# A change to a kernel

A Trainium2 kernel in Tile for eight cores. Each change is traced through the code before it is run; then its result is given, and at the end why.

## The inputs

From the reference program:

~~~python
D_MODEL = 1024
BATCH = 1
SEQ = 1024
DEPTH = 1
N_META = 16
RMS_EPS = 1e-6
MASK_VALUE = -1e30
LB_FLOOR = 1e-30
S5_WIDTH = D_MODEL // 4
S5_GROUP_CH = 16
S5_GROUPS = S5_WIDTH // S5_GROUP_CH
S5_STATE = 64
S5_DT_MIN = 1e-3
S5_DT_MAX = 1e-1
HGRN_WIDTH = D_MODEL // 4
HGRN_HEADS = 4
HGRN_HEAD_DIM = HGRN_WIDTH // HGRN_HEADS
HGRN_CHUNK = 64
ATTN_WIDTH = D_MODEL // 2
ATTN_HEADS = 4
ATTN_V_DIM = ATTN_WIDTH // ATTN_HEADS
ATTN_QK_DIM = ATTN_V_DIM // 2
ATTN_BLOCK = 128
ROPE_THETA = 10000.0
MIX_WIDTH = S5_WIDTH + HGRN_WIDTH + ATTN_WIDTH
IN_SECTION_WIDTHS = (S5_WIDTH, HGRN_WIDTH, HGRN_WIDTH, HGRN_WIDTH, HGRN_WIDTH, ATTN_WIDTH, ATTN_WIDTH, ATTN_WIDTH)
IN_WIDTH = sum(IN_SECTION_WIDTHS)
MOE_GROUPS = 4
MOE_EXPERTS_PER_GROUP = 4
MOE_EXPERTS = MOE_GROUPS * MOE_EXPERTS_PER_GROUP
MOE_TOP_K = 2
MOE_FF = 512
kernel_name = 'hymba_s5_hgrn2_diffattn_hmoe'
~~~

The reference program's inputs, by name, type and shape, before any split over the cores:

~~~text
x: bfloat16 [1, 1024, 1024]
meta_tokens: bfloat16 [16, 1024]
norm_mix_g: bfloat16 [1, 1024]
w_in: bfloat16 [1, 1024, 2816]
s5_lambda_re: bfloat16 [1, 16, 64]
s5_lambda_im: bfloat16 [1, 16, 64]
s5_log_dt: bfloat16 [1, 16]
s5_b_re: bfloat16 [1, 16, 64, 16]
s5_b_im: bfloat16 [1, 16, 64, 16]
s5_c_re: bfloat16 [1, 16, 16, 64]
s5_c_im: bfloat16 [1, 16, 16, 64]
s5_d: bfloat16 [1, 256]
s5_w_glu: bfloat16 [1, 256, 512]
hgrn_lower_bounds: bfloat16 [1, 256]
hgrn_norm_g: bfloat16 [1, 64]
diff_lambda_q1: bfloat16 [1, 64]
diff_lambda_k1: bfloat16 [1, 64]
diff_lambda_q2: bfloat16 [1, 64]
diff_lambda_k2: bfloat16 [1, 64]
diff_subln_g: bfloat16 [1, 128]
w_out: bfloat16 [1, 1024, 1024]
norm_ffn_g: bfloat16 [1, 1024]
moe_w_group: bfloat16 [1, 1024, 4]
moe_b_group: bfloat16 [1, 4]
moe_w_expert: bfloat16 [1, 1024, 16]
moe_b_expert: bfloat16 [1, 16]
moe_w_gate: bfloat16 [1, 16, 1024, 512]
moe_w_up: bfloat16 [1, 16, 1024, 512]
moe_w_down: bfloat16 [1, 16, 512, 1024]
final_norm_g: bfloat16 [1024]
~~~

## The kernel

This version passes the check below. Parts that the changes do not touch are left out, as marked.

~~~python
import numpy as np
import concourse.bass as bass
import concourse.tile as tile
from concourse import mybir
from concourse.kernels.custom_comms.operand import get_peer_info
from concourse.libnrt import ArmIdentity
F32 = mybir.dt.float32
I32 = mybir.dt.int32
BF = mybir.dt.bfloat16
F32R = mybir.dt.float32r
ALU = mybir.AluOpType
AF = mybir.ActivationFunctionType
AX = mybir.AxisListType
L = 1040
NM = 16
T = 1024
D = 1024
KT = 8
CAP = 48
SC = 208
NC5 = L // SC
EPS = 1e-6
GROUP = [list(range(8))]
CORE_AT = {(a.node_id_4, a.logical): a.pa for a in (ArmIdentity(k, n=512) for k in range(512))}
def input_shard_spec():
    c8 = ("core_a", "core_b", "hbm")
    return {
        "s5_lambda_re": (None, c8, None),
        "s5_lambda_im": (None, c8, None),
# ... lines 30 to 38 left out
    }
def _bf16(a):
    import ml_dtypes
    return np.asarray(a, np.float32).astype(ml_dtypes.bfloat16)
def _rope_tables():
    inv = (1.0 / (np.float32(10000.0) ** (np.arange(0, 64, 2, dtype=np.float32) / np.float32(64)))).astype(np.float32)
    ang = (np.arange(L, dtype=np.float32)[:, None] * inv[None, :]).astype(np.float32)
    c = np.cos(ang.astype(np.float64)).astype(np.float32).T
    s = np.sin(ang.astype(np.float64)).astype(np.float32).T
    cos = np.tile(c, (4, 1))
    sin = np.concatenate([-s, s, -s, s], 0)
    return np.ascontiguousarray(cos), np.ascontiguousarray(sin)
def _level_masks():
    s = np.arange(128)[:, None]
    t = np.arange(128)[None, :]
    out = [((s // 16 == t // 16) & (s <= t)).astype(np.float32)]
    for w in (16, 32, 64):
        out.append(((s // (2 * w) == t // (2 * w)) & ((s // w) % 2 == 0) & ((t // w) % 2 == 1)).astype(np.float32))
    return np.stack(out, 1)
def kernel(tc, ins, outs):
    nc = tc.nc
    pe, dve, act, pool, sp = nc.tensor, nc.vector, nc.scalar, nc.gpsimd, nc.sync
    out = outs[0]
    def const(arr, name):
        return nc.inline_tensor(np.ascontiguousarray(arr), name=name)
    idx = np.arange(128)
    c_ident = const(np.eye(128, dtype=np.float32), "c_ident")
    cosn, sinn = _rope_tables()
    c_cos = const(cosn, "c_cos")
    c_sin = const(sinn, "c_sin")
    dst = np.arange(128)
    pm = np.zeros((128, 128), np.float32)
    pm[dst ^ 32, dst] = 1.0
    c_perm = const(pm, "c_perm")
    c_lev = const(_level_masks(), "c_lev")
    c_time = const(np.tile(np.append(np.arange(SC + 1), 0.5).astype(np.float32)[None], (128, 1)), "c_time")
    negT = np.where(idx[:, None] > idx[None, :], -1e30, 0.0)
    c_neg = const(_bf16(np.stack([negT, negT.T], 1)), "c_neg")
    c_tri = const(_bf16((idx[:, None] < idx[None, :]).astype(np.float32)), "c_tri")
    c_iota = const(np.tile(np.arange(CAP, dtype=np.float32)[None], (128, 1)), "c_iota")
    from contextlib import ExitStack
    es = ExitStack()
    with es:
        pid = nc.partition_id()
        half = pid // 2
        MP = es.enter_context(tc.sbuf_pool(name="main", bufs=1, side="left"))
        recv = MP.tile([128, 8, 129], F32, name="recv")
        recv1 = MP.tile([128, 8, 128], F32, name="recv1")
        ident = MP.tile([128, 128], F32, name="ident")
        identb = MP.tile([128, 128], BF, name="identb")
        rq = MP.tile([128, 2, 16], F32, name="rq")
        KP = es.enter_context(tc.sbuf_pool(name="tk1", bufs=1, side="left"))
        mixes = ExitStack()
        es.enter_context(mixes)
        P = mixes.enter_context(tc.sbuf_pool(name="mix", bufs=1, side="left"))
        wk = P
# ... lines 95 to 98 left out
        PS = es.enter_context(tc.psum_pool(name="ps", bufs=1))
        def psum(name="ps", shape=(128, 512), dt=F32, tag="pa"):
            return PS.tile(list(shape), dt, tag=tag, bufs={"pa": 3, "pb": 3, "pv": 2}[tag], name=name)
        def sb(shape, dt=F32, name=None):
            return P.tile(list(shape), dt, name=name)
        def xs(shape, dt=F32, name=None):
            return xs_pool.tile(list(shape), dt, name=name)
        def rsqrt(x):
            m = x.shape[-1]
            y, t = rq[:, 0, 0:m], rq[:, 1, 0:m]
            dve.tensor_scalar(t.bitcast(I32), x.bitcast(I32), 1, None, ALU.arith_shift_right)
            dve.tensor_scalar(y.bitcast(I32), t.bitcast(I32), -1.0, 1597463007.0, ALU.mult, ALU.add)
            for i in range(3):
                dve.tensor_tensor(t, y, y, ALU.mult)
                dve.scalar_tensor_tensor(t, t, -0.5, x, ALU.mult, ALU.mult)
                dve.scalar_tensor_tensor(x if i == 2 else y, t, 1.5, y, ALU.add, ALU.mult)
        xt = []
        for b in range(8):
            if b % 2 == 0:
                tt = xs_pool.tile([128, 2, L], BF, name=f"xt{b}", tag=f"xt{b}", bufs=1)
            t = tt[:, b % 2, 0:D]
            (sp if b % 2 == 0 else act).dma_start(out=t, in_=ins["x"][0, b * 128:(b + 1) * 128, :])
            xt.append(t)
            if b == 1:
                act.dma_start(out=ident[:], in_=c_ident[:, :])
                gmix = sb([128, KT], BF, "gmix")
                sp.dma_start(out=gmix[:], in_=ins["norm_mix_g"][0, :].rearrange("(k p) -> p k", p=128))
        xm = xs([16, D], BF, "xm")
        sp.dma_start(out=xm[:], in_=ins["meta_tokens"][:, :])
# ... lines 128 to 135 left out
        ]
        gbc = lambda n: gmix[:].unsqueeze(2).to_broadcast([128, KT, n])
        wFl = xs([128, KT, 224], BF, "wFl")
        wFh, wTh = wF, wT
        wTl = xs([128, KT, 224], BF, "wTl")
        def fold(eng, w, wh, wl, o, n):
            wp = xs_pool.tile([128, KT, 224], F32, name="wp", bufs=1)
            eng.tensor_tensor(wp[:, :, 0:n], w[:, :, o:o + n], gbc(n), ALU.mult)
            act.copy(wh[:, :, o:o + n], wp[:, :, 0:n])
            dve.tensor_tensor(wl[:, :, o:o + n], wp[:, :, 0:n], wh[:, :, o:o + n], ALU.subtract)
        for (w, o, src, n) in cols:
            pool.dma_start(out=w[:, :, o:o + n], in_=win[0, :, bass.ds(src, n)].rearrange("(k p) c -> p k c", p=128))
        rcos = sb([128, SC + 2], F32, "rcos")
        rsin = sb([128, SC + 2], F32, "rsin")
        neg = sb([128, 2, 128], BF, "neg")
        lev = sb([128, 4, 128], F32, "lev")
        perm = xs([128, 128], F32, "perm")
        magc = sb([128, 1], F32, "magc")
        bs = sb([96, 256], BF, "bs")
        cT = sb([128, 2, 32], F32, "cT")
        dskf = sb([32, 1], F32, "dskf")
        xT = xs([128, KT, L], BF, "xT")
        ss = sb([128, 9], F32, "ss")
        rstd = sb([128, 9], F32, "rstd")
        rbc = xs([128, L], F32, "rbc")
        Sr = sb([128, L], F32, "Sr")
        Si = sb([128, L], F32, "Si")
        junk, junk2 = Sr, Si
        dve.memset(ss[:], 1.0)
        act.activation(junk[0:16, 0:D], xm[:], AF.Square, accum_out=ss[0:16, 8:9])
        def sumsq(bs_):
            for b in bs_:
                if b in (1, 4, 6):
                    act.activation(junk[:, 0:D], xt[b], AF.Square, accum_out=ss[:, b:b + 1])
                else:
                    dve.scalar_tensor_tensor(junk2[:, 0:D], xt[b], 1.0, xt[b], ALU.mult, ALU.mult, accum_out=ss[:, b:b + 1])
        sumsq([0, 1])
        for hf in range(2):
            for k2 in range(4):
                pt = psum(dt=BF, shape=(128, 2, 512), name="ptx", tag=("pa", "pv", "pa")[(4 * hf + k2) % 3])
                for kk in range(2):
                    for b in range(4):
                        pe.transpose(pt[:, kk, b * 128:(b + 1) * 128], xt[4 * hf + b][:, (2 * k2 + kk) * 128:(2 * k2 + kk + 1) * 128], identb[:])
                cs = slice(16 + 512 * hf, 528 + 512 * hf)
                (act.copy if k2 % 2 else dve.tensor_copy)(xT[:, 2 * k2:2 * k2 + 2, cs], pt[:])
            if hf == 0:
                pt = psum(dt=BF, shape=(128, 1024), name="ptm")
# ... lines 183 to 191 left out
        CH = [(0, 16), (16, 512), (528, 512)]
        def proj_feat(off, m, tag):
            out_ = []
            for (o, n) in CH:
                ps = psum(name="pf", tag=tag)
                i = 0
                for k in range(KT):
                    for w in (wFh, wFl):
                        pe.matmul(ps[0:m, 0:n], w[:, k, off:off + m], xT[:, k, o:o + n], start=(i == 0), stop=(i == 15))
                        i += 1
                out_.append((ps, o, n))
            return out_
# ... lines 204 to 207 left out
        zfm = sb([32, 16], F32, "zfm")
        vt = sb([128, 9, 258], BF, "vt")
        zit = sb([128, 9, 64], F32, "zit")
        send1 = sb([128, 8, 128], F32, "send1")
        send2a = sb([128, 8, 129], F32, "send2a")
        fB = proj_feat(128, 96, "pb")
        for i in range(2):
            psr = psum(name="psr", tag="pv")
            for b in range(4):
                pe.matmul(psr[:, b * 128:(b + 1) * 128], rstd[:, 4 * i + b:4 * i + b + 1].to_broadcast([128, 128]), ident[:], start=True, stop=True)
            act.copy(rbc[:, 16 + 512 * i:528 + 512 * i], psr[:])
        psm = psum(name="psm", tag="pv")
        pe.matmul(psm[:, 0:16], rstd[0:16, 8:9].to_broadcast([16, 128]), ident[0:16, 0:16], start=True, stop=True)
        act.copy(rbc[:, 0:16], psm[:, 0:16])
        def evac_b(ps, o, n):
            dve.tensor_tensor(uT[:, o:o + n], ps[0:32, 0:n], rbc[0:32, o:o + n], ALU.mult)
            act.copy(us[0:32, o:o + n], uT[:, o:o + n])
            act.copy(us[32:64, o:o + n], uT[:, o:o + n])
            pool.tensor_tensor(us[64:96, o:o + n], uT[:, o:o + n], us[0:32, o:o + n], ALU.subtract)
            if n == 16:
                dve.tensor_tensor(zfm[:], ps[64:96, 0:16], rbc[64:96, 0:16], ALU.mult)
            else:
                for jj in range(2):
                    j = (o - 16) // 256 + jj
                    cs = slice(jj * 256, jj * 256 + 256)
                    rs = slice(o + jj * 256, o + jj * 256 + 256)
                    dve.tensor_tensor(zq[32 * j:32 * j + 32, :], ps[32:64, cs], rbc[32:64, rs], ALU.mult)
                    dve.tensor_tensor(zf[32 * j:32 * j + 32, :], ps[64:96, cs], rbc[64:96, rs], ALU.mult)
        for (ps, o, n) in fB:
            evac_b(ps, o, n)
        timef = rcos
        sp.dma_start(out=lev[:], in_=c_lev[:, :, :])
        sp.dma_start(out=timef[:], in_=c_time[:, :])
        lam = spool.tile([128, 3], BF, name="lam")
        sp.dma_start(out=lam[:, 0:1], in_=ins["s5_lambda_re"][0].flatten().unsqueeze(1))
        sp.dma_start(out=lam[:, 1:2], in_=ins["s5_lambda_im"][0].flatten().unsqueeze(1))
        for g in range(2):
            sp.dma_start(out=lam[64 * g:64 * g + 64, 2:3], in_=ins["s5_log_dt"][0, g:g + 1].unsqueeze(1).to_broadcast([64, 1]))
        bmat = spool.tile([128, 2, 16], BF, name="bmat")
        sp.dma_start(out=bmat[:, 0, :], in_=ins["s5_b_re"][0].flatten_outer_dims())
        sp.dma_start(out=bmat[:, 1, :], in_=ins["s5_b_im"][0].flatten_outer_dims())
        cmat = spool.tile([32, 2, 64], BF, name="cmat")
        sp.dma_start(out=cmat[:, 0, :], in_=ins["s5_c_re"][0].flatten_outer_dims())
        sp.dma_start(out=cmat[:, 1, :], in_=ins["s5_c_im"][0].flatten_outer_dims())
        dsk = spool.tile([32, 1], BF, name="dsk")
        sp.dma_start(out=dsk[:], in_=ins["s5_d"][0, :].unsqueeze(1))
        v = spool.tile([128, 24], F32, name="v5")
        lamf = spool.tile([128, 3], F32, name="lamf")
        dve.tensor_copy(lamf[:], lam[:])
        LR, LI = lamf[:, 0:1], lamf[:, 1:2]
        c = lambda i: v[:, i:i + 1]
        act.activation(c(0), lamf[:, 2:3], AF.Exp)
        dve.tensor_tensor(c(1), LR, c(0), ALU.mult)
        dve.tensor_tensor(c(2), LI, c(0), ALU.mult)
        MAGIC = 12582912.0
        C1 = 6.28125
        C2 = float(2 * np.pi - 6.28125)
        def reduce_2pi(dst, phi, tmp):
            dve.tensor_scalar(tmp, phi, float(1.0 / (2 * np.pi)), MAGIC, ALU.mult, ALU.add)
            dve.tensor_scalar(tmp, tmp, -MAGIC, None, ALU.add)
            dve.scalar_tensor_tensor(dst, tmp, -C1, phi, ALU.mult, ALU.add)
            dve.scalar_tensor_tensor(dst, tmp, -C2, dst, ALU.mult, ALU.add)
# ... lines 270 to 306 left out
        bmf = spool.tile([128, 2, 16], F32, name="bmf")
        dve.tensor_copy(bmf[:], bmat[:])
        bb = spool.tile([128, 2, 32], F32, name="bb")
        dve.memset(bb[:], 0.0)
        tmp16 = spool.tile([128, 2, 16], F32, name="tmp16")
        dve.tensor_scalar(tmp16[:, 0, :], bmf[:, 1, :], c(16), None, ALU.mult)
        dve.tensor_scalar(tmp16[:, 1, :], bmf[:, 0, :], c(16), None, ALU.mult)
        for g in range(2):
            r = slice(64 * g, 64 * g + 64)
            q = slice(16 * g, 16 * g + 16)
            dve.scalar_tensor_tensor(bb[r, 0, q], bmf[r, 0, :], v[r, 15:16], tmp16[r, 0, :], ALU.mult, ALU.subtract)
            dve.scalar_tensor_tensor(bb[r, 1, q], bmf[r, 1, :], v[r, 15:16], tmp16[r, 1, :], ALU.mult, ALU.add)
        pst = psum(tag="pb")
        for i in range(2):
            pe.transpose(pst[0:32, i * 128:(i + 1) * 128], bb[:, i, :], ident[:])
        for r in (0, 64):
            act.copy(bs[r:r + 32, :], pst[0:32, 0:256])
        dve.tensor_tensor(bs[32:64, :], pst[0:32, 0:256], bs[0:32, :], ALU.subtract)
        cmf = spool.tile([32, 2, 64], F32, name="cmf")
        dve.tensor_copy(cmf[:, 0, :], cmat[:, 0, :])
        dve.tensor_scalar(cmf[:, 1, :], cmat[:, 1, :], -1.0, None, ALU.mult)
        dve.memset(cT[:], 0.0)
        pst = psum(tag="pb")
        for i in range(2):
            pe.transpose(pst[0:64, i * 32:(i + 1) * 32], cmf[:, i, :], ident[0:32, 0:32])
# ... lines 332 to 335 left out
        dve.tensor_copy(magc[:], mag)
        cosT = xs_pool.tile([128, L], F32, name="cosT", tag="xt0", bufs=1)
        sinT = xs_pool.tile([128, L], F32, name="sinT", tag="xt2", bufs=1)
        sp.dma_start(out=cosT[:], in_=c_cos[:, :])
        sp.dma_start(out=sinT[:], in_=c_sin[:, :])
        sp.dma_start(out=perm[:], in_=c_perm[:, :])
        sp.dma_start(out=neg[:], in_=c_neg[:, :, :])
        qs1 = sb([128, T], BF, "qs1")
        ks1 = sb([128, L], BF, "ks1")
        qs2 = sb([65, T], BF, "qs2")
        ks2 = sb([65, L], BF, "ks2")
        pool.memset(ks2[64:65, :], 1.0)
        def evac_a(ps, o, n):
            cs = slice(o, o + n)
            qkraw = xs_pool.tile([128, 512], F32, name="qkraw", bufs=2)
            qk2 = xs_pool.tile([128, 512], F32, name="qk2", bufs=1)
            ts = slice(0, n)
            dve.tensor_tensor(qkraw[:, ts], ps[:, 0:n], rbc[:, cs], ALU.mult)
            pp = psum(name="perm", tag="pv")
            pe.matmul(pp[:, 0:n], perm[:], qkraw[:, ts], start=True, stop=True)
            dve.tensor_tensor(qk2[:, ts], pp[:, 0:n], sinT[:, cs], ALU.mult)
            dve.tensor_tensor(qkraw[:, ts], qkraw[:, ts], cosT[:, cs], ALU.mult)
            dve.tensor_tensor(qkraw[:, ts], qkraw[:, ts], qk2[:, ts], ALU.add)
            if n > 16:
                qc = slice(o - 16, o - 16 + n)
                act.copy(qs1[0:64, qc], qkraw[0:64, ts])
                act.copy(qs2[0:64, qc], qkraw[0:64, ts])
                dve.tensor_tensor(qs1[64:128, qc], qkraw[0:64, ts], qs1[0:64, qc], ALU.subtract)
            act.copy(ks1[64:128, cs], qkraw[64:128, ts])
            act.copy(ks1[0:64, cs], qkraw[64:128, ts])
            dve.tensor_tensor(ks2[0:64, cs], qkraw[64:128, ts], ks1[64:128, cs], ALU.subtract)
        for (ps, o, n) in proj_feat(0, 128, "pa"):
            evac_a(ps, o, n)
        mx = wk.tile([128, 8, 4], F32, name="mx")
        dve.memset(mx[:], -1e38)
        for b in range(8):
            nk = 16 + 128 * (b + 1)
            pieces = [(o, min(512, nk - o)) for o in range(0, nk, 512)]
            for pi_, (o, n) in enumerate(pieces):
                ps = psum(name="pmx")
                dlo = nk - 128
                lastp = pi_ == len(pieces) - 1
                mlo, mhi = max(o, dlo), o + n
                has = mhi > mlo
                pe.matmul(ps[:, 0:n], qs1[:, 128 * b:128 * b + 128], ks1[:, o:o + n], start=True, stop=False)
                pe.matmul(ps[:, 0:n], qs1[0:64, 128 * b:128 * b + 128], ks2[0:64, o:o + n], start=False, stop=not has)
                if has:
                    pe.matmul(ps[:, mlo - o:mhi - o], identb[:], neg[:, 1, mlo - dlo:mhi - dlo], start=False, stop=True)
                dve.reduce_max(mx[:, b, pi_:pi_ + 1], ps[:, 0:n], AX.X)
        nmx = wk.tile([128, 8], F32, name="nmx")
        nmb = wk.tile([128, 8], BF, name="nmb")
        dve.reduce_max(nmx[:], mx[:], AX.X)
        dve.tensor_scalar(nmb[:], nmx[:], -1.0, None, ALU.mult)
        for i in range(2):
            ps = psum(name="pnm")
            for b in range(4):
                pe.matmul(ps[0:1, b * 128:(b + 1) * 128], nmb[:, 4 * i + b:4 * i + b + 1], identb[:], start=True, stop=True)
            act.copy(qs2[64:65, 512 * i:512 * i + 512], ps[0:1, :])
        pool.memset(vt[:, :, 128:129], 1.0)
        pool.memset(vt[:, :, 257:258], 0.0)
        for b in list(range(8)) + [8]:
            o, m = (16 + 128 * b, 128) if b < 8 else (0, 16)
            ps = psum(name="pt")
            i = 0
# ... lines 400 to 404 left out
            dve.scalar_tensor_tensor(vt[0:m, b, 129:257], ps[0:m, 0:128], rstd[0:m, b:b + 1], vt[0:m, b, 0:128], ALU.mult, ALU.subtract)
            act.activation(zit[0:m, b, :], ps[0:m, 128:192], AF.Copy, scale=rstd[0:m, b:b + 1])
            if b < 8:
                act.activation(send1[:, b, 96:128], ps[:, 192:224], AF.Copy, scale=rstd[:, b:b + 1])
        qh = wk.tile([128, 256], F32, name="qh")
        kh = wk.tile([128, 256], F32, name="kh")
        Fp = wk.tile([128, 256], F32, name="Fp")
        Bp = wk.tile([128, 256], F32, name="Bp")
        khm = wk.tile([32, 16], F32, name="khm")
        Fm = wk.tile([32, 16], F32, name="Fm")
        Bm = wk.tile([32, 16], F32, name="Bm")
        act.activation(qh[:], zq[:], AF.Tanh, scale=0.5)
        act.activation(Fp[:], zf[:], AF.Tanh, scale=0.5)
        act.activation(Fm[:], zfm[:], AF.Tanh, scale=0.5)
        dve.tensor_scalar(qh[:], qh[:], 0.5, 0.5, ALU.mult, ALU.add)
        pool.tensor_tensor(qh[:], qh[:], zq[:], ALU.mult)
        for f_, k_ in ((Fp, kh), (Fm, khm)):
            dve.tensor_scalar(k_[:], f_[:], -0.5, 0.5, ALU.mult, ALU.add)
            dve.tensor_scalar(f_[:], f_[:], 0.5, 0.5, ALU.mult, ALU.add)
            dve.tensor_scalar(f_[:], f_[:], 1e-30, None, ALU.add)
        pool.memset(Bp[:], 1.0)
        pool.memset(Bm[:], 1.0)
        def double(F, B, w, n, eng, last=False):
            Fv = F[:].rearrange("p (n two w) -> p n two w", two=2, w=w)
            Bv = B[:].rearrange("p (n two w) -> p n two w", two=2, w=w)
            m = n // (2 * w)
            pp = F.shape[0]
            eng.tensor_tensor(Bv[:, :, 0, :], Bv[:, :, 0, :], Fv[:, :, 1, w - 1:w].to_broadcast([pp, m, w]), ALU.mult)
            eng.tensor_tensor(Fv[:, :, 1, :], Fv[:, :, 1, :], Fv[:, :, 0, w - 1:w].to_broadcast([pp, m, w]), ALU.mult)
        for w in (1, 2, 4, 8):
            double(Fm, Bm, w, 16, pool)
        lq = [wk.tile([128, 256], F32, name=f"lq{i}") for i in range(5)]
        lk = [wk.tile([128, 256], F32, name=f"lk{i}") for i in range(5)]
        for w in (1, 2, 4):
            double(Fp, Bp, w, 256, dve)
        G = wk.tile([128, 256], F32, name="G")
        Gi = wk.tile([128, 256], F32, name="Gi")
        F8 = Fp[:].rearrange("p (n two w) -> p n two w", two=2, w=8)
        B8 = Bp[:].rearrange("p (n two w) -> p n two w", two=2, w=8)
        Gv = G[:].rearrange("p (n two w) -> p n two w", two=2, w=8)
        Giv = Gi[:].rearrange("p (n two w) -> p n two w", two=2, w=8)
        dve.tensor_scalar(Gv[:, :, 1, :], F8[:, :, 1, :], 1e-18, None, ALU.max)
        dve.tensor_scalar(Giv[:, :, 0, :], B8[:, :, 0, :], 1e-18, None, ALU.max)
        dve.reciprocal(Gv[:, :, 0, :], Giv[:, :, 0, :])
        dve.reciprocal(Giv[:, :, 1, :], Gv[:, :, 1, :])
        dve.tensor_tensor(lq[0][:], qh[:], G[:], ALU.mult)
        dve.tensor_tensor(lk[0][:], kh[:], Gi[:], ALU.mult)
        for li, w in enumerate((8, 16, 32, 64)):
            double(Fp, Bp, w, 256, dve)
            dve.tensor_tensor(lq[li + 1][:], qh[:], Fp[:], ALU.mult)
            pool.tensor_tensor(lk[li + 1][:], kh[:], Bp[:], ALU.mult)
        Fend = Fp
        dec = wk.tile([32, 8], F32, name="dec")
        for j in range(4):
            act.copy(dec[:, 2 * j:2 * j + 2], Fend[32 * j:32 * j + 32, :].rearrange("p (a w) -> p a w", w=128)[:, :, 127])
        dve.tensor_tensor(khm[:], khm[:], Bm[:], ALU.mult)
        zr_ = wk.tile([128, L], F32, name="zr_")
        zi_ = wk.tile([128, L], F32, name="zi_")
        cr = wk.tile([128, NC5, 4], F32, name="cr")
        def rot(t, m):
            return t[:, 0:SC].unsqueeze(1).to_broadcast([128, m, SC])
        def chunks(t, c0, m):
            return t[:, c0 * SC:(c0 + m) * SC].rearrange("p (c s) -> p c s", c=m)
        for c0, m in ((0, 2), (2, 2), (4, 1)):
            cs = slice(c0 * SC, (c0 + m) * SC)
            pr, pi = psum(name="pxr", tag="pb"), psum(name="pxi", tag="pb")
            pe.matmul(pr[:, 0:m * SC], bs[:, 0:128], us[:, cs], start=True, stop=True)
            pe.matmul(pi[:, 0:m * SC], bs[:, 128:256], us[:, cs], start=True, stop=True)
            prv, piv = (x[:, 0:m * SC].rearrange("p (c s) -> p c s", c=m) for x in (pr, pi))
            dve.tensor_tensor(chunks(zr_, c0, m), prv, rot(rcos, m), ALU.mult)
            dve.tensor_tensor(chunks(Sr, c0, m), piv, rot(rsin, m), ALU.mult)
            dve.tensor_tensor(chunks(zi_, c0, m), piv, rot(rcos, m), ALU.mult)
            dve.tensor_tensor(chunks(Si, c0, m), prv, rot(rsin, m), ALU.mult)
            pool.tensor_tensor(zr_[:, cs], zr_[:, cs], Sr[:, cs], ALU.add)
            pool.tensor_tensor(zi_[:, cs], zi_[:, cs], Si[:, cs], ALU.subtract)
        for c0 in range(NC5):
            cs = slice(c0 * SC, (c0 + 1) * SC)
            if c0:
                e = slice(c0 * SC - 1, c0 * SC)
                q = lambda i: cr[:, c0, i:i + 1]
                dve.tensor_tensor(q(2), Si[:, e], rsin[:, SC:SC + 1], ALU.mult)
                dve.tensor_tensor(q(3), Sr[:, e], rsin[:, SC:SC + 1], ALU.mult)
# ... lines 487 to 490 left out
        for c0, m in ((0, 2), (2, 2), (4, 1)):
            cs = slice(c0 * SC, (c0 + m) * SC)
            a1 = wk.tile([128, 2 * SC], F32, name="a1", bufs=1)
            a2 = wk.tile([128, 2 * SC], F32, name="a2", bufs=1)
# ... lines 495 to 501 left out
        for i in range(2):
# ... lines 503 to 506 left out
            dve.scalar_tensor_tensor(uT[:, cs], uT[:, cs], dskf[:, 0:1], psy[0:32, :], ALU.mult, ALU.add)
        psy = psum(name="psyt", tag="pb")
        for b in range(8):
            pe.transpose(psy[:, 32 * b:32 * b + 32], uT[:, 16 + 128 * b:144 + 128 * b], ident[0:32, 0:32])
        yt = wk.tile([128, 256], F32, name="yt")
        yg = wk.tile([128, 256], F32, name="yg")
        act.copy(yt[:], psy[:, 0:256])
        act.activation(yg[:], psy[:, 0:256], AF.Square)
        dve.tensor_scalar(yg[:], yg[:], 0.044715, 1.0, ALU.mult, ALU.add)
        dve.tensor_tensor(yg[:], yg[:], yt[:], ALU.mult)
        act.activation(yg[:], yg[:], AF.Tanh, scale=0.7978845608028654)
        dve.tensor_scalar(yg[:], yg[:], 0.5, 0.5, ALU.mult, ALU.add)
        dve.tensor_tensor(send1[:, :, 64:96], yg[:].rearrange("p (b c) -> p b c", b=8), yt[:].rearrange("p (b c) -> p b c", b=8), ALU.mult)
        kxT = wk.tile([128, 2, 128], F32, name="kxT")
        pst = psum(tag="pb", name="pkx")
        for i in range(2):
            pe.transpose(pst[:, i * 128:(i + 1) * 128], lk[4][:, i * 128:(i + 1) * 128], ident[:])
        pe.transpose(pst[0:16, 256:288], khm[:], ident[0:32, 0:32])
        act.copy(kxT[:].rearrange("p a b -> p (a b)"), pst[:, 0:256])
        kxm = wk.tile([16, 32], F32, name="kxm")
        act.copy(kxm[:], pst[0:16, 256:288])
        psU = psum(tag="pb", name="psU")
        S = wk.tile([32, 8, 64], F32, name="Sst")
        psUm = psum(tag="pb", name="psUm")
        pe.matmul(psUm[0:32, 0:64], kxm[:], zit[0:16, 8, :], start=True, stop=True)
        act.copy(S[:, 0, :], psUm[0:32, 0:64])
        for b in range(7):
            j, i = b // 2, b % 2
            pe.matmul(psU[0:32, b * 64:(b + 1) * 64], kxT[:, i, 32 * j:32 * j + 32], zit[:, b, :], start=True, stop=True)
        for b in range(7):
            dve.scalar_tensor_tensor(S[:, b + 1, :], S[:, b, :], dec[:, b:b + 1], psU[0:32, b * 64:(b + 1) * 64], ALU.mult, ALU.add)
        S4 = wk.tile([128, 2, 64], F32, name="S4")
        for j in range(4):
            act.copy(S4[32 * j:32 * j + 32, :, :], S[:, 2 * j:2 * j + 2, :])
        hsc = {}
        def hscore(b):
            j, i = b // 2, b % 2
            pr = slice(32 * j, 32 * j + 32)
            cs = slice(128 * i, 128 * i + 128)
            psc = psum(name="psc", tag="pb")
            for l in range(4):
                pe.matmul(psc[:, l * 128:(l + 1) * 128], lk[l][pr, cs], lq[l][pr, cs], start=True, stop=True)
            sc = wk.tile([128, 4, 128], F32, name="sc", bufs=3)
            dve.tensor_tensor(sc[:], psc[:].rearrange("p (l t) -> p l t", l=4), lev[:], ALU.mult)
            scs = wk.tile([128, 128], F32, name="scs", bufs=3)
            pool.tensor_tensor(sc[:, 0:2, :], sc[:, 0:2, :], sc[:, 2:4, :], ALU.add)
            pool.tensor_tensor(scs[:], sc[:, 0, :], sc[:, 1, :], ALU.add)
            hsc[b] = scs
        def hout(b):
            j, i = b // 2, b % 2
            pr = slice(32 * j, 32 * j + 32)
            cs = slice(128 * i, 128 * i + 128)
            po = psum(name="po", tag="pb")
            pe.matmul(po[:, 0:64], hsc[b][:], zit[:, b, :], start=True, stop=False)
            pe.matmul(po[:, 0:64], lq[4][pr, cs], S4[pr, i, :], start=False, stop=True)
            act.copy(send1[:, b, 0:64], po[:, 0:64])
        def soft(ps, n, hi, lo):
            m = hi.shape[0]
            pf = wk.tile([128, 512], F32, name="pf32", bufs=3)
            act.activation(hi, ps, AF.Exp, scale=0.125)
            act.activation(pf[0:m, 0:n], ps, AF.Exp, scale=0.125)
            dve.tensor_tensor(lo, pf[0:m, 0:n], hi, ALU.subtract)
        PTm = wk.tile([16, 2, T], BF, name="PTm")
        PT = [wk.tile([128, 2, T - 128 * j], BF, name=f"PT{j}") for j in range(8)]
        for i in range(2):
            ps = psum(name="psm")
            sl_ = slice(512 * i, 512 * i + 512)
            pe.matmul(ps[0:16, :], ks1[:, 0:16], qs1[:, sl_], start=True, stop=False)
            pe.matmul(ps[0:16, :], ks2[:, 0:16], qs2[:, sl_], start=False, stop=True)
            soft(ps[0:16, :], 512, PTm[:, 0, sl_], PTm[:, 1, sl_])
        def scores(j):
            q0 = 128 * j
            pieces = ([(q0, 512 - q0)] if q0 < 512 else []) + [(max(q0, 512), 1024 - max(q0, 512))]
            for pi_, (o, n) in enumerate(pieces):
                ps = psum(name="pss")
                pe.matmul(ps[:, 0:n], ks1[:, 16 + q0:144 + q0], qs1[:, o:o + n], start=True, stop=False)
                pe.matmul(ps[:, 0:n], ks2[:, 16 + q0:144 + q0], qs2[:, o:o + n], start=False, stop=(pi_ != 0))
                if pi_ == 0:
                    pe.matmul(ps[:, 0:128], identb[:], neg[:, 0, :], start=False, stop=True)
                soft(ps[:, 0:n], n, PT[j][:, 0, o - q0:o - q0 + n], PT[j][:, 1, o - q0:o - q0 + n])
        def values(b):
            ps = psum(name="ppv", tag="pv")
            qb = slice(128 * b, 128 * b + 128)
            terms = [(PTm[:, :, qb], vt[0:16, 8, :])] + [(PT[j][:, :, 128 * (b - j):128 * (b - j) + 128], vt[:, j, :]) for j in range(b + 1)]
            for i, (p_, v_) in enumerate(terms):
                pe.matmul(ps[:, 0:258], p_[:, 0, :], v_, start=(i == 0), stop=False)
                pe.matmul(ps[:, 0:129], p_[:, 1, :], v_[:, 0:129], start=False, stop=(i == b + 1))
            act.copy(send2a[:, b, :], ps[:, 0:129])
            dve.tensor_tensor(send2a[:, b, :], ps[:, 129:258], send2a[:, b, :], ALU.add)
        phA.close()
        W = es.enter_context(tc.sbuf_pool(name="wts", bufs=1, side="right", reuse_waits="tile"))
        wglu = W.tile([128, 2, 512], BF, name="wglu")
        wout = W.tile([128, KT, D], BF, name="wout")
        wg = W.tile([128, 2, KT, 512], BF, name="wg")
        wu = W.tile([128, 2, KT, 512], BF, name="wu")
        wd = W.tile([128, 2, 4, D], BF, name="wd")
        sp.dma_start(out=wglu[:], in_=ins["s5_w_glu"][0].rearrange("(k p) c -> p k c", p=128))
        sp.dma_start(out=wout[:], in_=ins["w_out"][0].rearrange("(k p) c -> p k c", p=128))
# ... lines 605 to 609 left out
        xo = KP.tile([128, D], BF, name="xo")
        sp.dma_start(out=xo[:], in_=ins["x"][0].rearrange("(p r) d -> p r d", r=8)[:, bass.ds(pid, 1), :].squeeze(1))
        wr = KP.tile([128, KT, 20], BF, name="wr")
        sp.dma_start(out=wr[:, :, 0:4], in_=ins["moe_w_group"][0].rearrange("(k p) c -> p k c", p=128))
        sp.dma_start(out=wr[:, :, 4:20], in_=ins["moe_w_expert"][0].rearrange("(k p) c -> p k c", p=128))
        br = KP.tile([128, 20], BF, name="br")
        sp.dma_start(out=br[:, 0:4], in_=ins["moe_b_group"][0:1, :].to_broadcast([128, 4]))
        sp.dma_start(out=br[:, 4:20], in_=ins["moe_b_expert"][0:1, :].to_broadcast([128, 16]))
        hng = KP.tile([128, 64], BF, name="hng")
        sp.dma_start(out=hng[:], in_=ins["hgrn_norm_g"][0:1, :].to_broadcast([128, 64]))
        sng = KP.tile([128, 1], BF, name="sng")
        sp.dma_start(out=sng[:], in_=ins["diff_subln_g"][0, :].unsqueeze(1))
        sngf = KP.tile([128, 1], F32, name="sngf")
        pool.tensor_copy(sngf[:], sng[:])
        lq4 = KP.tile([128, 4, 64], BF, name="lq4")
        for i, nme in enumerate(("diff_lambda_q1", "diff_lambda_k1", "diff_lambda_q2", "diff_lambda_k2")):
            sp.dma_start(out=lq4[:, i, :], in_=ins[nme][0:1, :].to_broadcast([128, 64]))
        gffn = KP.tile([128, KT], BF, name="gffn")
        sp.dma_start(out=gffn[:], in_=ins["norm_ffn_g"][0, :].rearrange("(k p) -> p k", p=128))
        gffnf = KP.tile([128, KT], F32, name="gffnf")
        pool.tensor_copy(gffnf[:], gffn[:])
        wrf = KP.tile([128, KT, 20], F32, name="wrf")
        pool.tensor_tensor(wrf[:], wr[:], gffnf[:].unsqueeze(2).to_broadcast([128, KT, 20]), ALU.mult)
        tri = KP.tile([128, 128], BF, name="tri")
        sp.dma_start(out=tri[:], in_=c_tri[:, :])
        st = KP.tile([128, 16], F32, name="st")
        iota = KP.tile([128, CAP], F32, name="iota")
        sp.dma_start(out=iota[:], in_=c_iota[:, :])
        lmf = KP.tile([128, 4, 64], F32, name="lmf")
        dve.tensor_copy(lmf[:], lq4[:])
        lp = KP.tile([128, 2, 64], F32, name="lp")
        lv = lmf[:].rearrange("p (a b) c -> p a b c", b=2)
        dve.tensor_tensor(lp[:], lv[:, :, 0, :], lv[:, :, 1, :], ALU.mult)
        ls = KP.tile([128, 4], F32, name="ls")
        dve.reduce_sum(ls[:, 0:2], lp[:], AX.X)
        act.activation(ls[:, 0:2], ls[:, 0:2], AF.Exp)
        dve.tensor_tensor(ls[:, 2:3], ls[:, 1:2], ls[:, 0:1], ALU.subtract)
        lam_init = 0.8 - 0.6
        dve.tensor_scalar(ls[:, 2:3], ls[:, 2:3], -lam_init, None, ALU.add)
        hscore(0)
        hscore(1)
        for j in range(8):
            if j + 2 < 8:
                hscore(j + 2)
            hout(j)
        with tc.collective(replica_groups=GROUP, shared_outs=[recv1[:]], sems=1) as cc:
            n = cc.remote_dma_broadcast_einops(recv1[:], send1[:], remote_sem=cc.sems[0], rearrange="R (a S) b f -> S (b a) R f", sizes={"a": 16})
            cc.wait_inc(cc.sems[0], n, acquire=[recv1[:]])
        scores(0)
        scores(1)
        for j in range(8):
            if j + 2 < 8:
                scores(j + 2)
# ... lines 663 to 666 left out
        mixed = KP.tile([128, 512], F32, name="mixed")
        rvv = recv1[:].rearrange("p (h c) f -> p h c f", c=2)
        oh = KP.tile([128, 4, 64], F32, name="oh")
        sqh = KP.tile([128, 4, 64], F32, name="sqh")
# ... lines 671 to 676 left out
        zt = KP.tile([128, 4, 2, 32], F32, name="zt")
        act.activation(zt[:], rvv[:, :, :, 96:128], AF.Tanh, scale=0.5)
        gz = KP.tile([128, 4, 64], F32, name="gz")
        pool.tensor_tensor(gz[:].rearrange("p h (c f) -> p h c f", c=2), rvv[:, :, :, 96:128], hng[:].rearrange("p (c f) -> p c f", c=2).unsqueeze(1).to_broadcast([128, 4, 2, 32]), ALU.mult)
        dve.scalar_tensor_tensor(gz[:], zt[:].rearrange("p h c f -> p h (c f)"), 1.0, gz[:], ALU.add, ALU.mult)
        dve.tensor_tensor(oh[:], oh[:], st[:, 4:8].unsqueeze(2).to_broadcast([128, 4, 64]), ALU.mult)
        dve.tensor_tensor(mixed[:, 256:512].rearrange("p (h f) -> p h f", h=4), oh[:], gz[:], ALU.mult)
        def transpose_split(t, srcs, tag, scale=None):
            m = len(srcs)
            ps = psum(name="ptr", tag=tag)
            for i in range(m):
                pe.transpose(ps[:, i * 128:(i + 1) * 128], srcs[i], ident[:])
            psv = ps[:, 0:m * 128].rearrange("p (i t) -> p i t", i=m)
            if scale is None:
                act.copy(t[:, :, 0, :], psv)
                dve.tensor_tensor(t[:, :, 1, :], psv, t[:, :, 0, :], ALU.subtract)
            else:
                act.activation(t[:, :, 0, :], psv, AF.Copy, scale=scale)
                dve.scalar_tensor_tensor(t[:, :, 1, :], psv, scale, t[:, :, 0, :], ALU.mult, ALU.subtract)
        gs = KP.tile([128, 256], F32, name="gs")
        pool.tensor_copy(gs[:].rearrange("p (r f) -> p r f", r=8), recv1[:, :, 64:96])
        gT = KP.tile([128, 2, 2, 128], BF, name="gT")
# ... lines 699 to 702 left out
        sg = KP.tile([128, 256], F32, name="sg")
# ... lines 704 to 706 left out
        mT1 = KP.tile([128, 4, 2, 128], BF, name="mT1")
# ... lines 708 to 713 left out
        TP = es.enter_context(tc.sbuf_pool(name="tok", bufs=1, side="left", reuse_waits="tile"))
        gfin = TP.tile([128, D], BF, name="gfin")
        sp.dma_start(out=gfin[:], in_=ins["final_norm_g"][:].unsqueeze(0).to_broadcast([128, D]))
        rl = TP.tile([128, 8], F32, name="rl")
# ... lines 718 to 720 left out
        oa = TP.tile([128, 4, 128], F32, name="oa")
        od = TP.tile([128, 4, 128], F32, name="od")
        sq = TP.tile([128, 128], F32, name="sq")
# ... lines 724 to 732 left out
        mT2 = TP.tile([128, 4, 2, 128], BF, name="mT2")
        transpose_split(mT2[:, 0:2], [od[:, hh, :] for hh in range(2)], "pa", sngf[:, 0:1])
        transpose_split(mT2[:, 2:4], [od[:, hh, :] for hh in range(2, 4)], "pa", sngf[:, 0:1])
        h = TP.tile([128, D], F32, name="h")
# ... lines 737 to 740 left out
        junk3 = TP.tile([128, D], F32, name="junk3")
# ... lines 742 to 746 left out
        tb = TP.tile([128, D], BF, name="tb")
        act.activation(tb[:], h[:], AF.Copy, scale=st[:, 8:9])
        hT = TP.tile([128, KT, 128], F32, name="hT")
# ... lines 750 to 757 left out
        lg = TP.tile([128, 20], F32, name="lg")
        dve.scalar_tensor_tensor(lg[:], psl[:, 0:20], st[:, 8:9], br[:], ALU.mult, ALU.add)
        rr = TP.tile([128, 16], F32, name="rr")
        r = lambda i, n=1: rr[:, i:i + n]
        dve.reduce_max(r(0), lg[:, 0:4], AX.X)
        ge = TP.tile([128, 4], F32, name="ge")
        goh = TP.tile([128, 4], F32, name="goh")
# ... lines 765 to 768 left out
        ev = TP.tile([128, 16], F32, name="ev")
        dve.tensor_tensor(ev[:].rearrange("p (g e) -> p g e", g=4), lg[:, 4:20].rearrange("p (g e) -> p g e", g=4), goh[:].unsqueeze(2).to_broadcast([128, 4, 4]), ALU.add)
        o1 = TP.tile([128, 16], F32, name="o1")
        o2 = TP.tile([128, 16], F32, name="o2")
        ev2 = TP.tile([128, 16], F32, name="ev2")
# ... lines 774 to 783 left out
        gate = TP.tile([128, 16], F32, name="gate")
        dve.tensor_scalar(gate[:], o2[:], r(7), None, ALU.mult)
        dve.scalar_tensor_tensor(gate[:], o1[:], r(6), gate[:], ALU.mult, ALU.add)
        maskb = TP.tile([128, 16], BF, name="maskb")
# ... lines 788 to 790 left out
        posm = TP.tile([128, 16], F32, name="posm")
        dve.scalar_tensor_tensor(posm[:], maskb[:], -10000.0, psp[:, 0:16], ALU.mult, ALU.add)
        dve.tensor_scalar(posm[:], posm[:], 10000.0, None, ALU.add)
        S1 = TP.tile([128, 16, CAP], BF, name="S1")
        Sg = TP.tile([128, 16, CAP], BF, name="Sg")
# ... lines 796 to 800 left out
        for e in range(2):
            sd = TP.tile([128, 8, KT, CAP], BF, name=f"send2_{e}", tag=f"bufa{e}", bufs=1)
            rc = TP.tile([128, 8, KT, CAP], BF, name=f"recv2_{e}", tag=f"bufb{e}", bufs=1)
# ... lines 804 to 815 left out
        NS = 8 * CAP
        NG = CAP // 16
        yrecv = TP.tile([E2, 8, D], BF, name="yrecv")
        for e in range(2):
            he = TP.tile([128, 4, CAP, 8], BF, name="he", bufs=2)
            for f in range(4):
# ... lines 822 to 827 left out
                sl = TP.tile([128, NS], F32, name="sl", bufs=2)
                act.activation(sl[:], pg[:, 0:NS], AF.Silu)
                dve.tensor_tensor(he[:, f].rearrange("p s r -> p r s"), sl[:].rearrange("p (r s) -> p r s", r=8), pu[:, 0:NS].rearrange("p (r s) -> p r s", r=8), ALU.mult)
            ysend = TP.tile([128, NG, D], BF, name=f"ysend{e}", tag=f"bufa{e}", bufs=1)
# ... lines 832 to 845 left out
        NQ = 2
        W_ = D // NQ
        every = [TP.tile([128, 8, W_], BF, name=f"every{q}", tag=f"bufb{q}", bufs=1) for q in range(NQ)]
        for t in every:
            dve.memset(t[:], 0.0)
        SgT = TP.tile([E2, 8, 128], BF, name="SgT")
# ... lines 852 to 856 left out
        hf_ = TP.tile([128, D], F32, name="hf_")
# ... lines 858 to 866 left out
        fin = [TP.tile([128, W_], BF, name=f"fin{q}") for q in range(NQ)]
# ... lines 868 to 888 left out
~~~

## The check

Each version is built for the chip and then run in the instruction-level simulator with its race detector on. The run must end, and the outputs must be finite and agree with the reference within bounds. A version can fail by a data race, a semaphore race, a deadlock, NaN or inf, wrong values, a read of memory that it has not written, or a refusal by the build. The simulator fills memory that was never written with NaN and refuses most reads of bytes that still belong to an earlier tile. Tile gives a tile its slot at its first write; tiles of one tag take their slots in the order in which the code first writes them, while other ready work may be reordered; a deadlock over slots is found when the kernel is built.

## Change 1, to the kernel above

~~~diff
--- before.py
+++ after.py
@@ -342,9 +342,11 @@
         sp.dma_start(out=neg[:], in_=c_neg[:, :, :])
         qs1 = sb([128, T], BF, "qs1")
         ks1 = sb([128, L], BF, "ks1")
-        qs2 = sb([65, T], BF, "qs2")
-        ks2 = sb([65, L], BF, "ks2")
-        pool.memset(ks2[64:65, :], 1.0)
+        qs2 = sb([128, T], BF, "qs2")
+        ks2 = sb([128, L], BF, "ks2")
+        dve.memset(qs2[64:128, :], 0.0)
+        dve.memset(ks2[64:128, :], 0.0)
+        dve.memset(ks2[64:65, :], 1.0)
         def evac_a(ps, o, n):
             cs = slice(o, o + n)
             qkraw = xs_pool.tile([128, 512], F32, name="qkraw", bufs=2)
@@ -378,7 +380,7 @@
                 mlo, mhi = max(o, dlo), o + n
                 has = mhi > mlo
                 pe.matmul(ps[:, 0:n], qs1[:, 128 * b:128 * b + 128], ks1[:, o:o + n], start=True, stop=False)
-                pe.matmul(ps[:, 0:n], qs1[0:64, 128 * b:128 * b + 128], ks2[0:64, o:o + n], start=False, stop=not has)
+                pe.matmul(ps[:, 0:n], qs2[:, 128 * b:128 * b + 128], ks2[:, o:o + n], start=False, stop=not has)
                 if has:
                     pe.matmul(ps[:, mlo - o:mhi - o], identb[:], neg[:, 1, mlo - dlo:mhi - dlo], start=False, stop=True)
                 dve.reduce_max(mx[:, b, pi_:pi_ + 1], ps[:, 0:n], AX.X)
@@ -548,7 +550,7 @@
                 pe.matmul(psc[:, l * 128:(l + 1) * 128], lk[l][pr, cs], lq[l][pr, cs], start=True, stop=True)
             sc = wk.tile([128, 4, 128], F32, name="sc", bufs=3)
             dve.tensor_tensor(sc[:], psc[:].rearrange("p (l t) -> p l t", l=4), lev[:], ALU.mult)
-            scs = wk.tile([128, 128], F32, name="scs", bufs=3)
+            scs = wk.tile([128, 128], F32, name="scs", bufs=5)
             pool.tensor_tensor(sc[:, 0:2, :], sc[:, 0:2, :], sc[:, 2:4, :], ALU.add)
             pool.tensor_tensor(scs[:], sc[:, 0, :], sc[:, 1, :], ALU.add)
             hsc[b] = scs
@@ -556,10 +558,13 @@
             j, i = b // 2, b % 2
             pr = slice(32 * j, 32 * j + 32)
             cs = slice(128 * i, 128 * i + 128)
-            po = psum(name="po", tag="pb")
-            pe.matmul(po[:, 0:64], hsc[b][:], zit[:, b, :], start=True, stop=False)
-            pe.matmul(po[:, 0:64], lq[4][pr, cs], S4[pr, i, :], start=False, stop=True)
-            act.copy(send1[:, b, 0:64], po[:, 0:64])
+            if b == 0:
+                hsc["po"] = psum(name="po", tag="pb")
+            po = hsc["po"][:, 64 * b:64 * b + 64]
+            pe.matmul(po, hsc[b][:], zit[:, b, :], start=True, stop=False)
+            pe.matmul(po, lq[4][pr, cs], S4[pr, i, :], start=False, stop=True)
+            if b % 4 == 3:
+                act.copy(send1[:, b - 3:b + 1, 0:64], hsc["po"][:, 64 * (b - 3):64 * (b + 1)].rearrange("p (b v) -> p b v", b=4))
         def soft(ps, n, hi, lo):
             m = hi.shape[0]
             pf = wk.tile([128, 512], F32, name="pf32", bufs=3)
@@ -646,11 +651,9 @@
         dve.tensor_tensor(ls[:, 2:3], ls[:, 1:2], ls[:, 0:1], ALU.subtract)
         lam_init = 0.8 - 0.6
         dve.tensor_scalar(ls[:, 2:3], ls[:, 2:3], -lam_init, None, ALU.add)
-        hscore(0)
-        hscore(1)
         for j in range(8):
-            if j + 2 < 8:
-                hscore(j + 2)
+            hscore(j)
+        for j in range(8):
             hout(j)
         with tc.collective(replica_groups=GROUP, shared_outs=[recv1[:]], sems=1) as cc:
             n = cc.remote_dma_broadcast_einops(recv1[:], send1[:], remote_sem=cc.sems[0], rearrange="R (a S) b f -> S (b a) R f", sizes={"a": 16})
~~~

### Trace

1. Hunks in order.
   - Hunk 1: `qs2` and `ks2` grow from 65 to 128 partitions. Rows 64 to 127 are zeroed on `dve`, and the ones row `ks2[64:65, :]` moves from `pool` to `dve`.
   - Hunk 2: the second max-loop matmul reads `qs2[:, ...]` and `ks2[:, ...]` in place of `qs1[0:64]` and `ks2[0:64]`.
   - Hunk 3: tag `scs` goes from 3 to 5 slots.
   - Hunk 4: eight `po` tiles of tag `pb` become one bank, 64 columns per b. Two `act.copy` calls, at b = 3 and b = 7, replace eight.
   - Hunk 5: all eight `hscore` calls come before all eight `hout` calls.

2. Who writes every byte of the wider operands?
   - `act.copy(qs2[0:64, qc], ...)` fills columns 0..511 and 512..1023 on rows 0..63.
   - `dve.tensor_tensor(ks2[0:64, cs], ...)` fills 0..15, 16..527 and 528..1039.
   - The memsets fill rows 64..127 of both tiles at full width. A start partition of 64 with 64 rows, and a one-row write at 64, are ordinary VectorE operands.
   - `ks2[64:65]` is written twice, zero then one. Both writes are on `dve` to overlapping bytes of one tile, so Tile tracks the write-after-write.
   - No row is left unwritten before the first read.

3. Does the max loop keep its value?
   - The old term was q_hi from `qs1[0:64]` times k_lo. The new term takes q_hi from `qs2[0:64]`, copied from the same `qkraw[0:64, ts]` into the same dtype.
   - Row 64 contributes qs2 = 0 times ks2 = 1, which is 0. Rows 65..127 contribute 0 times 0.
   - For b = 0, nk = 144 and one piece (0,144) is read. For b = 7, nk = 1040 and the pieces are 512, 512, 16. `ks2` has 1040 columns, so all are in bounds.
   - The sum is unchanged.

4. Could the later `act.copy(qs2[64:65, ...], ps[0:1, :])` reach row 64 before the max loop has read its zero? That copy reads `ps` from `nmb`, which comes from `reduce_max(nmx[:], mx[:], AX.X)` over all b. Every `mx` entry depends on its matmuls. The data chain orders the write after every read.

5. Do `scores` and the `PTm` loop change? They contract `ks2[:, ...]` with `qs2[:, ...]`, now with K = 128. Row 64 gives -max times 1 as before, and rows 65..127 give 0. Both operands have 128 partitions and the accumulation flags are untouched. The scores keep their values.

6. Slots, by hand: does `scs` with 5 slots deadlock when eight are written before the first `hout` in code order?
   - scs(0)..scs(4) take the five slots. scs(5) needs scs(0), which is released by `pe.matmul(po, hsc[b][:], ...)` of b = 0.
   - That matmul is the first write of `po`, the next tile in tag `pb` (3 slots), behind psc(0)..psc(7). So psc(7) must be written without needing scs(5).
   - psc(7) needs psc(4) released by the multiply into sc(4). sc(4) needs sc(1) free (3 slots), that is scs(1) written. This is available.
   - `po` then needs psc(5) released by the multiply into sc(5). sc(5) needs sc(2), freed by scs(2). This is available too.
   - hout(0) therefore runs while scs(5) waits for its slot, and frees the slot.

7. The remainder of that chain.
   - sc(6) needs sc(3), freed by scs(3). sc(7) needs sc(4), freed by scs(4). Neither needs scs(5).
   - scs(6) needs hout(1) and scs(7) needs hout(2). hout(5) waits for scs(5), which is written after hout(0).
   - On the PE queue the order is psc(0)..psc(7), hout(0)..hout(7). On Pool it is 0..7, and on DVE 0..7. No queue head waits for something behind itself on its own queue.
   - hout(0) must be scheduled ahead of Pool's scs(5), though it stands later in the code. Slots come at first write and other ready work may pass, and these are different engines and tags. Releases follow the accessors, so the `tile()` call for scs(5) does not revoke scs(0). No cycle is found.

8. Bank `po`: eight groups of 64 fp32 fill 512 columns, exactly one 2 KiB bank. Does `start=True` for b = 1 spoil b = 0?
   - The Trainium skill (PSUM) states that such a matmul clears the written bits of the whole bank on its quadrants, not the data. An open group in the bank would then be overwritten rather than added to.
   - Each b issues its start matmul and then its `stop=True` matmul before b + 1 starts. When b = 1 clears the bits, group 0 already has both terms.
   - MATMULs start and complete in program order (TensorE page), and Tile gives two TensorE instructions on one bank queue order. So the second matmul of b, even if it waits for `S4`, is not passed by the start of b + 1.
   - The sums stay separate.

9. Does PE write columns 256..319 for b = 4 while `act.copy` reads 0..255 for b = 3?
   - Both touch the same bank and quadrants, which would be a collision if unordered. Both go through the one tile `hsc["po"]`, and bank-level dependencies serialize a pair of different engines on the same bank.
   - hout(4) therefore waits for the copy. The copy waits for hout(3) and all earlier ones, since it reads their columns.
   - The copy at b = 7 reads 256..511 after hout(7).

10. Row tiles: the second matmul has K = 32 at partition 32j, the first K = 128. Between the K = 32 matmul of b = 1 (rows 0..31) and that of b = 2 (rows 32..63) stands the K = 128 start of b = 2, which uses every row group. Two disjoint row tiles never follow one another directly into this bank.

11. Shapes of the merged copy: for b = 3 the source is columns 0..255 rearranged to [128, 4, 64], and the destination `send1[:, 0:4, 0:64]` is [128, 4, 64]. For b = 7, blocks 4..7. Feature columns 64..127 of `send1` are written elsewhere as before. The collective reads `send1[:]` after both copies by tile dependency. The key "po" does not clash with the integer keys of `hsc`.

12. Space: `scs` adds 2 × 512 = 1024 bytes per partition in pool `mix`. The wider `qs2` and `ks2` add none, since bytes are reserved on all 128 partitions. The total cannot be formed because lines 95 to 98 and other allocations are left out. PSUM tags still claim 3 + 3 + 2 = 8 banks.

13. Weighing: no printed line yields a fault. The riskiest access is the scs(5) write against a slot held until hout(0). It is closed by the `po` first write depending on psc(0)..psc(7) and scs(0), all reachable without scs(5). Second is the shared accumulation bank, closed by each `start`/`stop` pair finishing in PE order before the next start. The forecast is that the version passes, with some doubt left over the slot schedule and the unseen space total.

Verdict before the run: it passes the check (chance of passing: 80 in 100).

### Result

The version failed with a data race.

~~~text
concourse.bass_interp.WorkerRaceCondition: Worker process crashed during simulation: 1 (exit code 1), 2 (exit code 1), 3 (exit code 1), 4 (exit code 1), 5 (exit code 1), 6 (exit code 1), 7 (exit code 1), 8 (exit code 1)
Worker 1 raised bass_rust.PsumBankConflict: PSUM bank conflict (core 0): PE WRITE(po_1232) and the earlier PE WRITE(po_1232) both use PSUM bank 7, partitions 0-31, and nothing orders them: the earlier instruction is PE instruction #875 and engine PE is only synchronized with PE instructions through #863. PSUM collision: two Tensor Engine matmuls from different row tiles (stationary operands at SBUF partitions 0 and 32, tiling mode 32x128) write the same PSUM bank quadrant (partitions 0-127 and 0-127) without ordering. The PE array runs different row tiles of one tiling mode concurrently; on tr [cut]
Prior Instruction I-1236 :  PE Matmult out=[dt.float32@po_1232_set+64:[[512, 128], [1, 64]]] in=[dt.float32@S4_1068_set+64:[[128, 32], [1, 64]], dt.float32@lq4_890_set+128:[[256, 32], [1, 128]]] start_tensor_calc=False stop_tensor_calc=True tile_size=(32, 128) tile_position=(0, 0)  layer=timed_kernel
Current Instruction I-1238 :  PE Matmult wait:S[Activation_88]>=100 out=[dt.float32@po_1232_set+128:[[512, 128], [1, 64]]] in=[dt.float32@S4_1068_set+4096:[[128, 32], [1, 64]], dt.float32@lq4_890_set+8192:[[256, 32], [1, 128]]] start_tensor_calc=False stop_tensor_calc=True tile_size=(32, 128) tile_position=(32, 0)  layer=timed_kernel
Prior Instruction Traceback:
File "kernel.py", line 657, in kernel
hout(j)
File "kernel.py", line 565, in hout
pe.matmul(po, lq[4][pr, cs], S4[pr, i, :], start=False, stop=True)
~~~

## Trying a fix

The message names two PE writes of `po_1232` in bank 7. The prior one, I-1236 (PE #875), writes from offset 64 at `tile_position=(0, 0)`: the `lq[4][pr, cs]` matmul of b = 1. The current one, I-1238, writes from offset 128 at `(32, 0)`: that of b = 2. PE is synchronized only through #863; the text is cut after "on tr". Since j = b // 2, `pr` moves to another row tile every second b, while `if b == 0:` now gives all eight b one bank. The K = 128 matmul between them supplies no ordering that the detector accepts, contrary to step 10, and Tile adds only queue order. A repair must give each row tile its own PSUM tile. One tile per j does this and still shares a bank and a copy between two b; no other printed PSUM tile takes two row tiles.

~~~diff
--- before.py
+++ after.py
@@ -559,11 +559,11 @@
             pr = slice(32 * j, 32 * j + 32)
             cs = slice(128 * i, 128 * i + 128)
-            if b == 0:
+            if i == 0:
                 hsc["po"] = psum(name="po", tag="pb")
-            po = hsc["po"][:, 64 * b:64 * b + 64]
+            po = hsc["po"][:, 64 * i:64 * i + 64]
             pe.matmul(po, hsc[b][:], zit[:, b, :], start=True, stop=False)
             pe.matmul(po, lq[4][pr, cs], S4[pr, i, :], start=False, stop=True)
-            if b % 4 == 3:
-                act.copy(send1[:, b - 3:b + 1, 0:64], hsc["po"][:, 64 * (b - 3):64 * (b + 1)].rearrange("p (b v) -> p b v", b=4))
+            if i == 1:
+                act.copy(send1[:, b - 1:b + 1, 0:64], hsc["po"][:, 0:128].rearrange("p (b v) -> p b v", b=2))
         def soft(ps, n, hi, lo):
             m = hi.shape[0]
~~~

Each `po` tile now sees K = 32 matmuls at one row tile only. Four tiles follow eight `psc` tiles in three `pb` slots: the first three need psc(5), psc(6) and psc(7) released, and the fourth waits for the copy at b = 1, which also orders the reused bank. None of these needs a later `hout`. Space is unchanged. A schedule problem around `scs` or a later hidden fault is the remaining risk, and a small one. Chance of passing: 90 in 100.

The patched version passed the check.

The run confirms that the collision report is gone and that the five-slot `scs` order and the paired copies pass the check; it was not made on a chip. The patch cures the fault. It gives up part of the merge: four `po` tiles and four copies, where the change had one and two. The cause says "must give each row tile its own PSUM tile"; a synchronization between the row tiles, or operands that use all rows, would also do.

## Why change 1 failed

The rule that decides the case is in the Trainium skill (PSUM): different row tiles may not write one bank at once, and software must order them. Tile adds only queue order between two TensorE instructions.

Before the change each b took its own `po` tile, and a slot was used again only after `act.copy` had read the old tile, so a wait stood between two row tiles in one bank.

The skill page measured collisions and silently wrong sums for overlapping row tiles of one mode. Whether the intervening K = 128 matmul, which needs every row group, keeps this pair apart on a chip was not run.

The trace in hindsight. Step 10 went wrong. It saw the right pair and closed it with "Two disjoint row tiles never follow one another directly into this bank." It took a K = 128 matmul in between for ordering, and the detector does not accept it as such.

Step 8 leaned on program order, though queue order is not enough across row tiles. Its conclusion on the accumulation bits is not contradicted: the patched version still puts two groups into each bank, one after the other, and its values agree with the reference.

Steps 6 and 7 found no cycle, and the runs agree: the patched version keeps five `scs` slots and all eight `hscore` calls ahead of `hout(0)`, and it passes. Step 13 repeated the error of step 10 when it called the shared bank closed by PE order.

To carry over. When matmuls with K below 128 at different start partitions are merged into one PSUM tile, check that a synchronization, not merely a full-array matmul issued between them, orders each pair of different row tiles of one tiling mode that write the same quadrant of that bank.
